# A change to a kernel

A Trainium2 kernel in raw Bass. Each change is traced through the code before it is run; then its result is given, and at the end why.

## The inputs

From the reference program:

~~~python
D_MODEL = 1024
BATCH = 1
SEQ = 1024
DEPTH = 1
DEC_BATCH = 8
DEC_SEQ = 4
PAST_LEN = 8192
PAGE_SIZE = 128
HEAD_DIM = 64
N_HEADS = 8
D_ATTN = N_HEADS * HEAD_DIM
D_CONV = D_MODEL - D_ATTN
CONV_WIDTH = 3
WINDOWS = (128, 512, 2048)
DILATIONS = (1, 4, 16)
MAX_WINDOW = max(WINDOWS)
Q_BLOCK = 128
D_IN = 3 * D_ATTN + 3 * D_CONV
D_FF = -(-8 * D_MODEL // (3 * 256)) * 256
RMS_EPS = 1e-6
ATTN_SCALE = HEAD_DIM ** -0.5
NEG_INF = -1e30
kernel_name = "hymba_longnet_shortconv_step"
_drawn_inputs = setup_inputs
def setup_inputs(seed: int = 0) -> dict:
    key = jax.random.key(seed)
    ks = jax.random.split(key, 16)
    f32 = jnp.float32
    n_buf = min(MAX_WINDOW, PAST_LEN)
    def nrm(k, shape, scale):
        return jax.random.normal(k, shape, f32) * scale
    return {
        'x_prompt': nrm(ks[0], (BATCH, SEQ, D_MODEL), 1.0),
        'x_sample': nrm(ks[1], (DEC_BATCH, DEC_SEQ, D_MODEL), 1.0),
        'state_attn_k': nrm(ks[2], (DEPTH, DEC_BATCH, n_buf, N_HEADS, HEAD_DIM), 1.0),
        'state_attn_v': nrm(ks[3], (DEPTH, DEC_BATCH, n_buf, N_HEADS, HEAD_DIM), 1.0),
        'state_conv': nrm(ks[4], (DEPTH, DEC_BATCH, CONV_WIDTH - 1, D_CONV), 1.0),
        'norm_mix_g': 1.0 + nrm(ks[5], (DEPTH, D_MODEL), 0.01),
        'w_in': nrm(ks[6], (DEPTH, D_MODEL, D_IN), D_MODEL ** -0.5),
        'w_conv': nrm(ks[7], (DEPTH, CONV_WIDTH, D_CONV), CONV_WIDTH ** -0.5),
        'w_out': nrm(ks[8], (DEPTH, D_ATTN + D_CONV, D_MODEL), (D_ATTN + D_CONV) ** -0.5),
        'norm_ffn_g': 1.0 + nrm(ks[9], (DEPTH, D_MODEL), 0.01),
        'w_gate': nrm(ks[10], (DEPTH, D_MODEL, D_FF), D_MODEL ** -0.5),
        'w_up': nrm(ks[11], (DEPTH, D_MODEL, D_FF), D_MODEL ** -0.5),
        'w_down': nrm(ks[12], (DEPTH, D_FF, D_MODEL), D_FF ** -0.5),
        'norm_final_g': 1.0 + nrm(ks[13], (D_MODEL,), 0.01),
    }
def setup_inputs(seed=0):
    import zlib
    import numpy as np
    out = dict(_drawn_inputs(seed))
    spreads = {}
    factors = {'norm_mix_g': 3.827,
     'norm_ffn_g': 39.864,
     'norm_final_g': 30.028,
     'state_attn_k': 2.942,
     'state_attn_v': 3.572}
    for name, (base, spread) in spreads.items():
        noise = np.random.default_rng([zlib.crc32(name.encode()), seed]).standard_normal(out[name].shape)
        drawn = base * np.exp(spread * noise) if base else spread * noise
        out[name] = __import__('jax').numpy.asarray(drawn.astype(out[name].dtype))
    for name, factor in factors.items():
        out[name] = (out[name] * factor).astype(out[name].dtype)
    return out
~~~

## The kernel

This version passes the check below. Parts that the changes do not touch are left out, as marked.

~~~python
from contextlib import ExitStack
import numpy as np
import concourse.bass as bass
from concourse import mybir
F32 = mybir.dt.float32
F32R = mybir.dt.float32r
I32 = mybir.dt.int32
I16 = mybir.dt.int16
ALU = mybir.AluOpType
ACT = mybir.ActivationFunctionType
AX = mybir.AxisListType
P = 128
D = 1024
KT = D // P
PROMPT = 1024
NB, NT = 8, 4
SAMP = NB * NT
TOK = PROMPT + SAMP
NC = 3
CH = TOK // NC
HEADS, HD = 8, 64
DA = HEADS * HD
PAST = 2048
FF = 2816
GROUPS = FF // (2 * P)
EPS = 1e-6
LN2, LN3 = float(np.log(2.0)), float(np.log(3.0))
MASKED = -1e30
SLOPE = [2.0 ** -(h + 1) for h in range(HEADS)]
FAR = 1536
KEYS = 4 * FAR // 16 + PAST - FAR
KBLK = KEYS // P
ROW = KEYS + SAMP
HALF = ROW // 2
QK_UNITS, V_UNITS, CONV_UNITS, OUT_UNITS, FFN_UNITS = 8, 4, 12, 8, 6 * GROUPS
UNITS = QK_UNITS + V_UNITS + CONV_UNITS + OUT_UNITS + FFN_UNITS
# ... lines 37 to 39 left out
RING = 3
STAGE = 2
PROWS = 4
QK_JOBS = QK_UNITS * NC
VT = PROMPT // P + 1
V_JOBS = 2 * VT
CONV_JOBS = CONV_UNITS * NC
IN_JOBS = QK_JOBS + V_JOBS + CONV_JOBS
def f32(ap):
    return ap.bitcast(F32)
def build(nc, xT, w, gains, taps, conv_state, state_k, state_v, yT, kT, v_out, conv_tail):
    with ExitStack() as ctx:
        def sb(name, shape, dt=F32):
            return ctx.enter_context(nc.sbuf_tensor(name, shape, dt))
        def sem(name):
            return ctx.enter_context(nc.semaphore(name))
# ... lines 56 to 62 left out
        with nc.sbuf_tensor("v_buf", [P, 2, 2048], F32) as v_buf:
# ... lines 64 to 92 left out
        with nc.sbuf_tensor("resid", [P, KT * TOK], F32) as resid:
# ... lines 94 to 126 left out
        ps = ctx.enter_context(nc.psum_tensor("ps", [P, 8, 512], F32))
        qk_d = nc.dram_tensor("qk_d", [8, P, 2, TOK], F32).ap()
        v_d = nc.dram_tensor("v_d", [HEADS, P, KT, P], F32).ap()
# ... lines 130 to 165 left out
        def norm_slot(which, i):
            return sq6[i % 6] if which == 0 else out32[:, 2 + i % 2, :]
        def cols(c):
            return slice(CH * c, CH * (c + 1))
        @block.sync
        def _(sp):
            def unit(u, slot=None):
                if slot is not None or u >= STAGE:
                    sp.wait_ge(w_split, 2 * (u - STAGE) + 2)
                s = u % STAGE if slot is None else slot
                sp.dma_start(w_stage[:, s, :], w[u]).then_inc(w_in[s], 16)
# ... lines 177 to 184 left out
            def load_keys(m):
                b, hp = divmod(m, 4)
                if m >= 2:
                    sp.wait_ge(s_scored, m - 1)
                sp.dma_start(k_ring[m % 2][:, :, SAMP * (1 - b):SAMP * (1 - b) + KEYS],
                             state_k[hp, :, 4 * b:4 * b + 4, :]).then_inc(k_ld[m % 2], 16)
            def load_values(n):
                b, i = divmod(n, KBLK)
                if n >= 2:
                    sp.wait_ge(s_pv, n - 1)
                sp.dma_start(v_ring[n % 2], state_v[i, :, 4 * b:4 * b + 4, :]).then_inc(v_ld[n % 2], 16)
            for u in range(QK_UNITS):
# ... lines 197 to 205 left out
                if u in FIRST_KEYS_BEHIND:
                    sp.wait_ge(y_done, NC * KT)
                    load_keys(FIRST_KEYS_BEHIND.index(u))
            for i in range(V_JOBS):
                j, vb, tt = QK_JOBS + i, i // VT, i % VT
# ... lines 211 to 222 left out
                if i in SCORES_BEHIND:
                    load_keys(SCORES_BEHIND.index(i) + 2)
            unit(15)
            sp.wait_ge(job_done, QK_JOBS + V_JOBS)
# ... lines 227 to 251 left out
            def load_head(hh, tile):
                r = slice(HD * hh, HD * hh + HD)
                s = st_in[hh]
                for half in range(2):
                    d = slice(HD * half, HD * half + HD)
                    sp.dma_start(f32(st_q[hh][d]), qk_d[tile, r, half, 0:PROMPT]).then_inc(s, 16)
                    sp.dma_start(f32(st_khi[hh][d]), qk_d[4 + tile, r, 0, 0:PROMPT]).then_inc(s, 16)
                    sp.dma_start(f32(st_klo[hh][d]), qk_d[4 + tile, r, 1, 0:PROMPT]).then_inc(s, 16)
                sp.dma_start(f32(st_v[hh]), v_d[2 * tile + hh]).then_inc(s, 16)
# ... lines 261 to 291 left out
        def _(pool):
# ... lines 293 to 297 left out
            def split(u, slot, stage, arrived, released, hi=None, lo=None):
                pool.wait_ge(w_in[stage], arrived)
                if released is not None:
                    pool.wait_ge(job_done, released)
                    pool.tensor_tensor(gate_cell[:, 0:1], ones[:, 0:1], ones[:, 0:1], ALU.mult)
                hi, lo = (w_hi[:, slot, :], w_lo[:, slot, :]) if hi is None else (hi, lo)
                pool.tensor_copy(hi, w_stage[:, stage, :]).then_inc(w_split, 1)
                pool.wait_ge(w_split, 2 * u + 1)
                pool.tensor_tensor(lo, w_stage[:, stage, :], f32(hi), ALU.subtract).then_inc(w_split, 1)
            def straight(u):
                if u in (CONV0 - 1, FFN0 + 3, UNITS - 1):
                    split(u, None, u % STAGE, 16 * (u // STAGE + 1), None, last_hi, last_lo)
                    return
                before = FFN0 if u == FFN0 + 6 else u - RING
                split(u, u % RING, u % STAGE, 16 * (u // STAGE + 1), jobs_through(before) if u >= RING else None)
# ... lines 313 to 328 left out
            def conv_low(p):
                pool.wait_ge(conv_hi, p + 1)
                pool.tensor_tensor(pair_lo[:, p, :], acc_c, f32(pair_hi[:, p, :]), ALU.subtract).then_inc(conv_lo, 1)
            for u in range(3, OUT0 + 1):
                straight(u)
                if u >= CONV0 + 5 and (u - CONV0 - 5) % 3 == 0:
                    conv_low((u - CONV0 - 5) // 3)
            conv_low(3)
            def normalise(it, s):
                it, back, s = lagged(it, s)
                n = P * (s % KT + 1)
                if s % KT >= POOL_TILE:
                    pool.wait_ge(rec_done, 16 * it + s + 1 - 16 * back)
                    pool.tensor_tensor(prow[s % PROWS][:, 0:n], prow[s % PROWS][:, 0:n],
                                       row_rec[:, s % 4:s % 4 + 1].broadcast_to([P, n]),
                                       ALU.mult).then_inc(pool_normed, 1)
            def tick(it, s, first=False, last=False):
                if in_range(s - 1, first, last):
                    normalise(it, s - 1)
# ... lines 348 to 353 left out
            def hidden_low(it, u):
                g, half = lows_behind(u)
                if g is None:
                    return
                for i in range(NC * half, NC * half + NC):
                    f, c = divmod(i, NC)
                    pool.wait_ge(hid_hi, 12 * it + 6 * g + i + 1)
                    pool.tensor_tensor(pair_lo[:, 2 * (g % 2) + f, cols(c)], silu[:, f, cols(c)],
                                       f32(pair_hi[:, 2 * (g % 2) + f, cols(c)]), ALU.subtract).then_inc(hid_lo, 1)
# ... lines 363 to 383 left out
        def _(pe):
            def unit_ready(u):
                pe.wait_ge(w_split, 2 * u + 2)
            def three_pass(out, unit_slot, k, wcols, rhs_hi, rhs_lo, first, last):
                w = (last_hi, last_lo) if unit_slot is None else (w_hi[:, unit_slot], w_lo[:, unit_slot])
                hi, lo = w[0][:, wcols], w[1][:, wcols]
                pe.matmul(out, hi, rhs_hi, start=first, stop=False)
                pe.matmul(out, hi, rhs_lo, start=False, stop=False)
                return pe.matmul(out, lo, rhs_hi, start=False, stop=last)
            def tile_job(bank, c, slot):
                for k in range(KT):
                    mm = three_pass(ps[:, bank, 0:CH], slot, k, slice(P * k, P * k + P),
                                    act_hi[:, k, cols(c)], act_lo[:, k, cols(c)], k == 0, k == KT - 1)
                mm.then_inc(job_done, 1)
# ... lines 398 to 424 left out
            def sample_turn(b):
                first, own = SAMP * (1 - b), KEYS * b
                pe.wait_ge(s_exped, b + 1)
                for i in range(KBLK):
                    mm = pe.transpose(ps[:, 6 + i // 4, P * (i % 4):P * (i % 4) + P],
                                      s_row[:, first + P * i:first + P * i + P], ident[:, :])
                pe.transpose(ps[0:SAMP, 7, 384:512], s_row[:, own:own + SAMP], ident[:, :]).then_inc(s_turned, 1)
            def sample_own_values(b):
                pe.wait_ge(s_copied, 3 * b + 3)
                if b:
                    pe.wait_ge(s_kept, 1)
                for j in range(4):
                    pe.matmul(ps[32 * j:32 * j + 32, 5, :], s_turn[0:SAMP, 7, 32 * j:32 * j + 32], v_s[:, :],
                              start=True, stop=False)
            def sample_values(n):
                b, i = divmod(n, KBLK)
                pe.wait_ge(v_ld[n % 2], 16 * (n // 2 + 1))
                for j in range(4):
                    mm = pe.matmul(ps[32 * j:32 * j + 32, 5, :], s_turn[:, i, 32 * j:32 * j + 32], v_ring[n % 2][:, j, :],
                                   start=False, stop=(i == KBLK - 1))
                mm.then_inc(s_pv, 1)
            def sample_channels(b):
                pe.wait_ge(s_weighed, b + 1)
                for n in range(4):
                    mm = pe.matmul(ps[:, 5, 16 * n:16 * n + 16], o_b[:, P * n:P * n + P], sel_t[:, :],
                                   start=True, stop=True)
                mm.then_inc(s_chan, 1)
            for i in range(V_JOBS):
# ... lines 453 to 467 left out
                if i in SCORES_BEHIND:
                    sample_scores(SCORES_BEHIND.index(i))
            def conv_bank_free(cj):
                if cj < 0:
                    pe.wait_ge(job_copied, QK_JOBS + 12 + conv_bank(cj) + 1)
                    return
                p, r = divmod(cj, 9)
                pe.wait_ge((h_copied, c_used, b_used)[r // NC], NC * p + r % NC + 1)
            for cj in range(CONV_JOBS):
# ... lines 477 to 486 left out
                if cj in VALUES_BEHIND:
                    sample_values(VALUES_BEHIND.index(cj))
                for m in range(4):
                    if cj == LATE_SCORES_BEHIND[m]:
# ... lines 491 to 497 left out
                if cj in LATE_VALUES_BEHIND:
                    sample_values(KBLK + LATE_VALUES_BEHIND.index(cj))
                if cj == 31:
                    sample_channels(1)
# ... lines 502 to 504 left out
            def scores(it, s):
                it, back, s = lagged(it, s)
                hh, i = divmod(s, KT)
                if i == 0:
                    pe.wait_ge(st_in[hh], 112 * it + 112 * (1 - back))
                if not (is_first(it, back) and s < 2):
                    pe.wait_ge(biased, 16 * it + s - 1 - 16 * back)
                q = st_q[hh][:, P * i:P * i + P]
                for half, width in score_blocks(i):
                    kc = slice(512 * half, 512 * half + width)
                    out = ps[:, 2 * (s % 2) + half, 0:width]
                    pe.matmul(out, q, st_khi[hh][:, kc], start=True, stop=False)
                    mm = pe.matmul(out, q, st_klo[hh][:, kc], start=False, stop=True)
                mm.then_inc(scored, 1)
            def turn(it, s):
                it, back, s = lagged(it, s)
                if is_first(it, back) and s == 0:
                    pe.wait_ge(b_used, 12)
                    pe.wait_ge(s_kept, 2)
                done, per = (pool_normed, 2 * (KT - POOL_TILE)) if s % KT >= POOL_TILE else (normed, 2 * POOL_TILE)
                pe.wait_ge(done, per * it + norstd_through(s) - per * back)
                for f, (fs, bank, k0, nk) in enumerate(FILLS):
                    if fs != s:
                        continue
                    if not (is_first(it, back) and f < 3):
                        pe.wait_ge(pt_lo_done, 24 * it + f - 2 - 24 * back)
                    for k in range(nk):
                        mm = pe.transpose(ps[:, bank, P * k:P * k + P],
                                          prow[s % PROWS][:, P * (k0 + k):P * (k0 + k) + P], ident[:, :])
                    mm.then_inc(turned, 1)
            def values(it, s):
                it, back, s = lagged(it, s)
                u = s // 2
                hh, i = divmod(s, KT)
                pe.wait_ge(pt_lo_done, 24 * it + fills_through(s) - 24 * back)
                if not (is_first(it, back) and u == 0):
                    pe.wait_ge(o_sum, 8 * it + u - 8 * back)
                for k in range(i + 1):
                    qs = slice(P, 256) if k == i else slice(0, 256)
                    out = ps[:, 7, qs]
                    pe.matmul(out, st_v[hh][:, k, :], pts_hi[u % 2][:, k, qs], start=(k == 0), stop=False)
                    mm = pe.matmul(out, st_v[hh][:, k, :], pts_lo[u % 2][:, k, qs], start=False, stop=(k == i))
                mm.then_inc(pv_done, 1)
            def tick(it, s, first=False, last=False):
                if (s - VALUES_LAG) % 2 == 1 and in_range(s - VALUES_LAG, first, last):
                    values(it, s - VALUES_LAG)
                if in_range(s - TURN_LAG, first, last):
                    turn(it, s - TURN_LAG)
                if not last:
                    scores(it, s)
            for s in range(16):
                tick(0, s, first=True)
            for it in range(1, 4):
                for s in range(16):
                    tick(it, s)
            for s in range(LAST_TICKS):
                tick(4, s, last=True)
            pe.wait_ge(o_sum, 32)
            pe.wait_ge(mix_lo, 4 * HEADS)
            pe.wait_ge(s_mixed, 2)
            pe.wait_ge(conv_lo, 4)
            def sum_of_squares(which, c):
                pe.wait_ge((h_ss, last_ss)[which], chunk_end(which, c))
                if which == 0 and c == 2:
                    pe.wait_ge(mean_sq, NC + 1)
                bank = 6 + c % 2 if which == 0 else c
                pe.matmul(ps[:, bank, 0:CH], ones[:, :], ssum[:, cols(c)], start=True, stop=True).then_inc(ss_all, 1)
            for j, (n, c) in enumerate(OUT_ORDER):
                unit_ready(OUT0 + n)
                if j >= 6:
                    pe.wait_ge(h_done, j - 5)
                for k in range(KT):
                    hi, lo = (act_hi, act_lo) if k < 4 else (pair_hi, pair_lo)
                    mm = three_pass(ps[:, j % 6, 0:CH], (OUT0 + n) % RING, k, slice(P * k, P * k + P),
                                    hi[:, k % 4, cols(c)], lo[:, k % 4, cols(c)], k == 0, k == KT - 1)
                mm.then_inc(job_done, 1)
                if j in SUMS_BEHIND:
                    sum_of_squares(0, SUMS_BEHIND.index(j))
            def gate_up(it, g, first=False):
                if first:
                    for i, (n, c) in enumerate(FIRST_JOBS):
                        if n == 0:
                            pe.wait_ge(lo_done, LOWS + KT * (c + 1))
                        if n >= 2:
                            pe.wait_ge(silu_done, FIRST_GATES.index((n - 2, c)) + 1)
                        unit_ready(FFN0 + n)
                        tile_job(3 * (n % 2) + c, c, None if n == 3 else (FFN0 + n) % RING)
                        if i == 0:
                            sum_of_squares(0, 2)
                    return
                for n in range(4):
                    u = FFN0 + 6 * g - 2 + n
                    unit_ready(12 * it + u)
                    for c in range(NC):
                        if n >= 2:
                            pe.wait_ge(silu_done, 12 * it + 6 * g + 3 * (n - 2) + c + 1)
                        elif it == 0 and g == 1:
                            pe.wait_ge(hidden, FIRST_GATES.index((n, c)) + 1)
                        else:
                            pe.wait_ge(hidden, 12 * it + 6 * (g - 1) + 3 * n + c + 1)
                        tile_job(3 * (n % 2) + c, c, u % RING)
            def down(it, g, last=False):
                u0 = UNITS - 2 if last else FFN0 + 6 * (g + 1) + 2
                unit_ready(u0 + 1 if last else 12 * it + u0 + 1)
                pe.wait_ge(hid_lo, 12 * it + 6 * g + 6)
                if last:
                    pe.wait_ge(added, NC * KT * (GROUPS - 1))
                else:
                    pe.wait_ge(hidden, 12 * it + 6 * (g + 1) + 1)
                for i in range(NC * KT):
                    n, c = LAST_ORDER[i] if last else divmod(i, NC)
                    if i >= 2:
                        if last:
                            pe.wait_ge(h_done, NC * KT + i - 1)
                        else:
                            pe.wait_ge(added, 48 * it + 24 * g + i - 1)
                    for f in range(2):
                        hi, lo = (last_hi, last_lo) if last and f else (w_hi[:, (u0 + f) % RING], w_lo[:, (u0 + f) % RING])
                        hi, lo = hi[:, P * n:P * n + P], lo[:, P * n:P * n + P]
                        out = ps[:, 6 + i % 2, 0:CH]
                        x_hi, x_lo = (t[:, 2 * (g % 2) + f, cols(c)] for t in (pair_hi, pair_lo))
                        pe.matmul(out, hi, x_hi, start=(f == 0), stop=False)
                        pe.matmul(out, hi, x_lo, start=False, stop=False)
                        mm = pe.matmul(out, lo, x_hi, start=False, stop=(f == 1))
                    mm.then_inc(job_done, 1)
                    if last and i in LAST_SUMS_BEHIND:
                        sum_of_squares(1, LAST_SUMS_BEHIND.index(i))
                if last:
                    sum_of_squares(1, 2)
            gate_up(0, 0, first=True)
            for it in range(5):
                for g in (1, 2):
                    gate_up(it, g)
                    down(it, g - 1)
            down(5, 0, last=True)
        @block.scalar
        def _(act):
            def copy(out, in_):
                return act.activation(out, in_, ACT.Copy)
            def take_root(which, c):
                act.wait_ge(mean_sq, NC * which + c + 1)
                act.activation(rstd[:, cols(c)], rstd[:, cols(c)], ACT.Sqrt).then_inc(root, 1)
            def normal_hi(which, c):
                for k in range(KT):
                    i = KT * c + k
                    if which == 1 and c == NC - 1:
                        for _ in range(SILU_BEHIND.get(k, 0)):
                            next(first_silus)
                    act.wait_ge(y_done, NC * KT * which + i + 1)
                    copy(act_hi[:, k, cols(c)], norm_slot(which, i)).then_inc(hi_done, 1)
            for k in range(KT):
                act.wait_ge(x_in[k], 16)
                if k >= 2:
                    act.wait_ge(ss_done, k - 1)
                act.activation(sq[k % 2], res[:, k, :], ACT.Square).then_inc(sq_done, 1)
            for c in range(NC):
                take_root(0, c)
            for c in range(NC):
                normal_hi(0, c)
            for j in range(QK_JOBS + V_JOBS):
                act.wait_ge(job_done, j + 1)
                if j >= 2:
                    act.wait_ge(part_lo, j - 1)
                if rows_before(j):
                    act.wait_ge(rows_stored[j % 2], 16 * rows_before(j))
                if j < QK_JOBS:
                    copy(out32[:, j % 2, :], ps[:, j % 6, 0:CH]).then_inc(job_copied, 1)
                else:
                    i = j - QK_JOBS
                    m = P if i % VT < VT - 1 else SAMP
                    copy(out32[0:m, j % 2, 0:256], ps[0:m, i % 6, 0:256]).then_inc(job_copied, 1)
            def sample_exp(b):
                act.wait_ge(s_biased, b + 1)
                act.activation(s_row, s_row, ACT.Exp, scale=-1.0, bias=s_neg[:, b:b + 1],
                               accum_out=s_sum[:, b:b + 1]).then_inc(s_exped, 1)
            def sample_turned(b):
                act.wait_ge(s_turned, b + 1)
                if b:
                    act.wait_ge(s_pv, KBLK)
                else:
                    for c in range(2):
                        act.wait_ge(part_stored[c], 16 * PARTS_STORED[c])
                copy(s_turn[:, 0:4, :], ps[:, 6, :].rearrange("p (i r) -> p i r", i=4)).then_inc(s_copied, 1)
                copy(s_turn[:, 4:7, :], ps[:, 7, 0:384].rearrange("p (i r) -> p i r", i=3)).then_inc(s_copied, 1)
                copy(s_turn[0:SAMP, 7, :], ps[0:SAMP, 7, 384:512]).then_inc(s_copied, 1)
            def conv_gates(p):
                if p:
                    act.wait_ge(c_used, NC * p)
                else:
                    act.wait_ge(tables_done, 1)
                for c in range(NC):
                    cj = 9 * p + c
                    act.wait_ge(job_done, QK_JOBS + V_JOBS + cj + 1)
                    copy(h_c[:, cols(c)], ps[:, conv_bank(cj), 0:CH]).then_inc(h_copied, 1)
            def conv_high(p):
                act.wait_ge(b_used, NC * p + NC)
                copy(pair_hi[:, p, :], acc_c).then_inc(conv_hi, 1)
            sample_exp(0)
            conv_gates(0)
            sample_turned(0)
            conv_high(0)
            conv_gates(1)
            sample_exp(1)
            sample_turned(1)
            conv_high(1)
            conv_gates(2)
            conv_high(2)
            conv_gates(3)
            conv_high(3)
            def exponentials(it, s):
                act.wait_ge(biased, 16 * it + s + 1)
                n = P * (s % KT + 1)
                act.activation(prow[s % PROWS][:, 0:n], prow[s % PROWS][:, 0:n], ACT.Exp, scale=-1.0,
                               bias=row_neg[:, s % 4:s % 4 + 1],
                               accum_out=row_sum[:, s % 4:s % 4 + 1]).then_inc(exped, 1)
            def high(it, s):
                it, back, s = lagged(it, s)
                u = s // 2
                for f, (fs, bank, k0, nk) in enumerate(FILLS):
                    if fs != s:
                        continue
                    act.wait_ge(turned, 24 * it + f + 1 - 24 * back)
                    if not (is_first(it, back) and u < 2):
                        act.wait_ge(pv_done, 8 * it + u - 1 - 8 * back)
                    copy(pts_hi[u % 2][:, k0:k0 + nk, P * (s % 2):P * (s % 2) + P],
                         ps[:, bank, 0:P * nk].rearrange("p (k t) -> p k t", k=nk)).then_inc(pt_hi_done, 1)
            def lower_half(it, s):
                it, back, s = lagged(it, s)
                u = s // 2
                act.wait_ge(pv_done, 8 * it + u + 1 - 8 * back)
                if not (is_first(it, back) and u < 2):
                    act.wait_ge(o_sum, 8 * it + u - 1 - 8 * back)
                copy(o_low[u % 2], ps[HD:P, 7, 0:256]).then_inc(low_done, 1)
            def outputs(it, s):
                it, back, s = lagged(it, s)
                u = s // 2
                r = slice(HD * (u // 4), HD * (u // 4) + HD)
                act.wait_ge(o_sum, 8 * it + u + 1 - 8 * back)
                copy(act_hi[r, it - back, 256 * (u % 4):256 * (u % 4) + 256], o32[u % 2][r]).then_inc(mix_hi, 1)
            def tick(it, s, first=False, last=False):
                if not last:
                    exponentials(it, s)
                if (s - HALF_LAG) % 2 == 1 and in_range(s - HALF_LAG, first, last):
                    lower_half(it, s - HALF_LAG)
                if in_range(s - HIGH_LAG, first, last):
                    high(it, s - HIGH_LAG)
                if (s - MIX_LAG) % 2 == 1 and in_range(s - MIX_LAG, first, last):
                    outputs(it, s - MIX_LAG)
            for s in range(16):
                tick(0, s, first=True)
            with act.Fori(1, 4) as it:
                for s in range(16):
                    tick(it, s)
            for s in range(LAST_TICKS):
                tick(4, s, last=True)
            def square(which, j):
                n, c = H_ORDERS[which][j]
                act.wait_ge(h_done, NC * KT * which + j + 1)
                if j >= 6:
                    act.wait_ge((h_ss, last_ss)[which], j - 5)
                act.activation(sq6[j % 6], res[:, n, cols(c)], ACT.Square).then_inc(h_sq, 1)
            def first_silu():
                for i, (f, c) in enumerate(FIRST_GATES):
                    act.wait_ge(job_done, OUT_JOB0 + 24 + FIRST_JOBS.index((f, c)) + 1)
                    yield act.activation(silu[:, f, cols(c)], ps[:, 3 * f + c, 0:CH], ACT.Silu).then_inc(silu_done, 1)
            first_silus = first_silu()
            for j in range(NC * KT):
                square(0, j)
                if j in SUMS_BEHIND:
                    take_root(1, SUMS_BEHIND.index(j))
                    normal_hi(1, SUMS_BEHIND.index(j))
            take_root(1, 2)
            normal_hi(1, 2)
            def gates(it, g, first=False):
                job = 72 * it + FFN_JOB0 + 36 * g
                if first:
                    for _ in first_silus:
                        pass
                for i in range(0 if first else 6):
                    f, c = divmod(i, NC)
                    act.wait_ge(job_done, job + i + 1)
                    act.wait_ge(hid_lo, 12 * it + 6 * (g - 1) + i + 1)
                    act.activation(silu[:, f, cols(c)], ps[:, 3 * f + c, 0:CH], ACT.Silu).then_inc(silu_done, 1)
                for i in range(6):
                    f, c = divmod(i, NC)
                    act.wait_ge(hidden, FIRST_GATES.index((f, c)) + 1 if first else 12 * it + 6 * g + i + 1)
                    if not first:
                        act.wait_ge(job_done, job)
                    copy(pair_hi[:, 2 * (g % 2) + f, cols(c)], silu[:, f, cols(c)]).then_inc(hid_hi, 1)
            gates(0, 0, first=True)
            with act.Fori(0, 5) as it:
                for g in (1, 2):
                    gates(it, g)
            for j in range(NC * KT):
                square(1, j)
                if j - 1 in LAST_SUMS_BEHIND:
                    take_root(2, LAST_SUMS_BEHIND.index(j - 1))
            take_root(2, 2)
        @block.vector
        def _(dve):
            chain = Chain(dve, dve_chain)
            def count_steps(out, age, age_n, n_i, a, b, scale):
                yield chain(dve.tensor_scalar(n_i, age_n, 3, None, ALU.bitwise_and))
                yield chain(dve.tensor_scalar(b, n_i, 0.0, None, ALU.is_equal))
                yield chain(dve.scalar_tensor_tensor(a, age, 512.0, b, ALU.is_le, ALU.mult))
                yield chain(dve.scalar_tensor_tensor(a, age, 128.0, a, ALU.is_le, ALU.add))
                yield chain(dve.tensor_scalar(n_i, age_n, 15, None, ALU.bitwise_and))
                yield chain(dve.tensor_scalar(b, n_i, 0.0, None, ALU.is_equal))
                yield chain(dve.scalar_tensor_tensor(b, age, 2048.0, b, ALU.is_le, ALU.mult))
                yield chain(dve.tensor_tensor(a, a, b, ALU.add))
                yield chain(dve.scalar_tensor_tensor(a, age, 0.0, a, ALU.is_ge, ALU.mult))
                yield chain(dve.tensor_scalar(b, a, 0.0, MASKED * scale, ALU.is_equal, ALU.mult))
                yield chain(dve.tensor_scalar(out, a, 2.0, LN2 * scale, ALU.is_equal, ALU.mult))
                yield chain(dve.tensor_tensor(out, out, b, ALU.add))
                yield chain(dve.tensor_scalar(b, a, 3.0, LN3 * scale, ALU.is_equal, ALU.mult))
                yield chain(dve.tensor_tensor(out, out, b, ALU.add))
            def row_constants():
                chain(dve.tensor_scalar(row_i[:, 1:2], row_i[:, 0:1], 3, None, ALU.arith_shift_right))
                chain(dve.tensor_scalar(row_i[:, 2:3], row_i[:, 1:2], 3, None, ALU.bitwise_and))
                chain(dve.tensor_scalar(row_i[:, 3:4], row_i[:, 0:1], 7, None, ALU.bitwise_and))
                chain(dve.tensor_copy(row_f[:, 1:4], row_i[:, 1:4]))
                chain(dve.tensor_scalar(slope_i[:, :], row_f[:, 3:4], -2.0 ** 23, 129 * 2.0 ** 23, ALU.mult, ALU.add))
                chain(dve.tensor_scalar(slope_n[:, :], slope_i[:, :].bitcast(F32), -1.0, None, ALU.mult))
                chain(dve.tensor_scalar(head_mask[:, :, :], head_i, row_f[:, 3:4], None, ALU.is_equal))
                chain(dve.tensor_scalar(sel_t[:, :], col_i[:, :], row_f[:, 1:2], None, ALU.is_equal))
            def key_steps():
                token, turn = row_f[:, 1:2], row_f[:, 2:3]
                own = key_age.rearrange("p (n k) -> p n k", k=SAMP)[:, 0:30:29, :]
                ok = key_a.rearrange("p (n k) -> p n k", k=SAMP)[:, 0:30:29, :]
                yield chain(dve.tensor_scalar(key_age[:, SAMP:SAMP + KEYS], key_i[:, :], turn, None, ALU.add))
                yield chain(dve.tensor_scalar(own, own_i[:, :, :], token, None, ALU.add))
                yield chain(dve.tensor_scalar(ok, own, turn, None, ALU.is_le))
                yield chain(dve.scalar_tensor_tensor(own, own, 1.0, ok, ALU.add, ALU.mult))
                yield chain(dve.tensor_scalar(own, own, 1.0, None, ALU.subtract))
                yield chain(dve.tensor_copy(key_t, key_age))
                yield from count_steps(key_bias, key_age, key_t, key_n, key_a, key_b, 8.0)
                yield chain(dve.scalar_tensor_tensor(key_bias, key_age, slope_n[:, 0:1], key_bias, ALU.mult, ALU.add))
            def table_steps():
                yield from key_steps()
                yield from count_steps(count8, age_i[:, :], age_i[:, :], work[:, 2048:2560].bitcast(I16),
                                       work[:, 0:1024], work[:, 1024:2048], 8.0)
            def mean_square(which, c):
                if which == 0:
                    dve.wait_ge(ss_done, KT)
                else:
                    dve.wait_ge(ss_all, NC * (which - 1) + c + 1)
                bank = 6 + c % 2 if which == 1 else c
                dve.tensor_scalar(rstd[:, cols(c)], ps[:, bank, 0:CH], 1.0 / D, EPS, ALU.mult, ALU.add).then_inc(mean_sq, 1)
            def normal(which, c, k, dst):
                if k == 0:
                    dve.wait_ge(root, NC * which + c + 1)
                    chain(dve.reciprocal(rstd[:, cols(c)], rstd[:, cols(c)]))
                dve.scalar_tensor_tensor(dst, res[:, k, cols(c)], g_sb[:, which, k:k + 1], rstd[:, cols(c)],
                                         ALU.mult, ALU.mult).then_inc(y_done, 1)
            def norm(which, c):
                def low(i):
                    k = i % KT
                    if which == 0 and k % 2:
                        return
                    dve.wait_ge(hi_done, NC * KT * which + i + 1)
                    dve.tensor_tensor(act_lo[:, k, cols(c)], norm_slot(which, i), f32(act_hi[:, k, cols(c)]),
                                      ALU.subtract).then_inc(lo_done, 1)
                for k in range(KT):
                    i = KT * c + k
                    if which == 0 and i >= 6:
                        dve.wait_ge((lo_done, pool_lo)[k % 2], i // 2 - 2)
                    elif which and i >= 2:
                        dve.wait_ge(lo_done, LOWS + i - 1)
                    normal(which, c, k, norm_slot(which, i))
                    if k >= 1:
                        low(i - 1)
                low(KT * c + KT - 1)
# ... lines 877 to 879 left out
            for c in range(NC):
                norm(0, c)
            dve.memset(neg8slope[:, :], -8.0 * SLOPE[0])
            dve.wait_ge(made, 2)
# ... lines 884 to 886 left out
            def low_part(j, hi, lo, src, wait):
                dve.wait_ge(part_hi, wait)
                dve.tensor_tensor(lo, src, f32(hi), ALU.subtract).then_inc(part_lo, 1)
            def put_own(m):
                b, hp = divmod(m, 4)
                if m >= 2:
                    dve.wait_ge(s_scored, m - 1)
                dve.tensor_copy(k_ring[m % 2][:, :, KEYS * b:KEYS * b + SAMP],
                                k_s[:, hp, :].unsqueeze(1).broadcast_to([P, 4, SAMP])).then_inc(own_put, 1)
            his = 0
            for j in range(QK_JOBS + V_JOBS):
                dve.wait_ge(job_copied, j + 1)
                src, hl = out32[:, j % 2, :], out_hl[:, j % 2, :]
                if j < QK_JOBS:
                    n, c = QK_ORDER[j]
                    if c == NC - 1 and n < 4:
                        if n == 0:
                            dve.wait_ge(q_zeroed, 1)
# ... lines 905 to 911 left out
                else:
# ... lines 913 to 915 left out
                    hi, lo = parts[:, :, 0, :], parts[:, :, 1, :]
                if j >= QK_JOBS and tt == VT - 1:
                    dve.tensor_copy(v_s[:, 256 * vb:256 * vb + 256],
                                    out32[0:SAMP, j % 2, 0:256]).then_inc(part_lo, 1)
                else:
# ... lines 921 to 924 left out
                    low_part(j, hi, lo, src, his)
                next(tables, None)
                if j == QK_JOBS - 1:
                    dve.wait_ge(k_kept, 4)
                    put_own(0)
                    put_own(1)
                if j - QK_JOBS in SCORES_BEHIND:
                    put_own(SCORES_BEHIND.index(j - QK_JOBS) + 2)
            for _ in tables:
                pass
            dve.memset(u_c[:, 0:2], 0.0).then_inc(tables_done, 1)
            def sample_biased(b):
                dve.wait_ge(s_scored, 4 * b + 4)
                if b == 0:
                    for c in range(2):
                        dve.wait_ge(rows_stored[c], 16 * ROWS_STORED[c])
                else:
                    dve.wait_ge(s_turned, b)
                dve.tensor_tensor_reduce(
                    s_row.rearrange("p (a n) -> p a n", a=2), ps[:, 6:8, 0:HALF],
                    key_bias[:, SAMP * b:SAMP * b + ROW].rearrange("p (a n) -> p a n", a=2), -HD ** -0.5, 3e38,
                    ALU.add, ALU.min, s_neg[:, b:b + 1]).then_inc(s_biased, 1)
            def sample_weighed(b):
                dve.wait_ge(s_pv, KBLK * (b + 1))
                dve.wait_ge(s_scored, 8)
                chain(dve.reciprocal(s_rec[:, b:b + 1], s_sum[:, b:b + 1]))
                dve.scalar_tensor_tensor(o_b, ps[:, 5, :], s_rec[:, b:b + 1],
                                         head_mask[:, :, :].rearrange("p h d -> p (h d)"), ALU.mult,
                                         ALU.mult).then_inc(s_weighed, 1)
            def sample_kept(b):
                dve.wait_ge(s_chan, b + 1)
                dve.tensor_copy(o_s[:, :, 16 * b:16 * b + 16],
                                ps[:, 5, 0:64].rearrange("p (n t) -> p n t", n=4)).then_inc(s_kept, 1)
# ... lines 958 to 988 left out
            def conv_out(p):
                for c in range(NC):
                    cj = 9 * p + 2 * NC + c
                    dve.wait_ge(job_done, QK_JOBS + V_JOBS + cj + 1)
                    dve.tensor_tensor(acc_c[:, cols(c)], ps[:, conv_bank(cj), 0:CH], acc_c[:, cols(c)],
                                      ALU.mult).then_inc(b_used, 1)
            def head_bias(hh):
                chain(dve.scalar_tensor_tensor(bias_h[hh], age_i[:, :], neg8slope[:, 0:1], count8, ALU.mult, ALU.add))
                chain(dve.tensor_scalar(neg8slope[:, :], neg8slope[:, :], 0.5, None, ALU.mult))
# ... lines 998 to 1024 left out
            def reciprocals(it, s):
                it, back, s = lagged(it, s)
                dve.wait_ge(exped, 16 * it + s + 1 - 16 * back)
                dve.reciprocal(row_rec[:, s % 4:s % 4 + 1], row_sum[:, s % 4:s % 4 + 1]).then_inc(rec_done, 1)
            def biased_scores(it, s):
                hh, i = divmod(s, KT)
                n = P * (i + 1)
                dve.tensor_tensor_reduce(
                    prow[s % PROWS][:, 0:n],
                    ps[:, 2 * (s % 2):2 * (s % 2) + 2, :].rearrange("p a b -> p (a b)")[:, 0:n],
                    bias_h[hh][:, 896 - P * i:1024], -HD ** -0.5, 3e38, ALU.add, ALU.min,
                    row_neg[:, s % 4:s % 4 + 1]).then_inc(biased, 1)
            def normalise(it, s):
                it, back, s = lagged(it, s)
                n = P * (s % KT + 1)
                if s % KT >= POOL_TILE:
                    return
                dve.wait_ge(rec_done, 16 * it + s + 1 - 16 * back)
                dve.tensor_scalar(prow[s % PROWS][:, 0:n], prow[s % PROWS][:, 0:n], row_rec[:, s % 4:s % 4 + 1], None,
                                  ALU.mult).then_inc(normed, 1)
            def low_probs(it, s):
                it, back, s = lagged(it, s)
                u = s // 2
                for f, (fs, bank, k0, nk) in enumerate(FILLS):
                    if fs != s:
                        continue
                    dve.wait_ge(pt_hi_done, 24 * it + f + 1 - 24 * back)
                    qs = slice(P * (s % 2), P * (s % 2) + P)
                    dve.tensor_tensor(pts_lo[u % 2][:, k0:k0 + nk, qs],
                                      ps[:, bank, 0:P * nk].rearrange("p (k t) -> p k t", k=nk),
                                      f32(pts_hi[u % 2][:, k0:k0 + nk, qs]), ALU.subtract).then_inc(pt_lo_done, 1)
            def outputs(it, s):
                it, back, s = lagged(it, s)
                u = s // 2
                r = slice(HD * (u // 4), HD * (u // 4) + HD)
                if not (is_first(it, back) and u < 2):
                    dve.wait_ge(mix_lo, 8 * it + u - 1 - 8 * back)
                dve.wait_ge(low_done, 8 * it + u + 1 - 8 * back)
                dve.tensor_tensor(o32[u % 2][r], ps[0:HD, 7, 0:256], o_low[u % 2], ALU.add).then_inc(o_sum, 1)
            def mixed(it, s):
                it, back, s = lagged(it, s)
                u = s // 2
                r = slice(HD * (u // 4), HD * (u // 4) + HD)
                qs = slice(256 * (u % 4), 256 * (u % 4) + 256)
                dve.wait_ge(mix_hi, 8 * it + u + 1 - 8 * back)
                dve.tensor_tensor(act_lo[r, it - back, qs], o32[u % 2][r], f32(act_hi[r, it - back, qs]),
                                  ALU.subtract).then_inc(mix_lo, 1)
            def tick(it, s, first=False, last=False):
                if not last:
                    if s % KT == BIAS_TICK:
                        head_bias((s // KT + 1) % 2)
                    dve.wait_ge(scored, 16 * it + s + 1)
                    if not (first and s < PROWS):
                        back = 1 if s < PROWS else 0
                        dve.wait_ge(turned, 24 * it + fills_through((s - PROWS) % 16) - 24 * back)
                if in_range(s - 1, first, last):
                    reciprocals(it, s - 1)
                if not last:
                    biased_scores(it, s)
                if (s - SUM_LAG) % 2 == 1 and in_range(s - SUM_LAG, first, last):
                    outputs(it, s - SUM_LAG)
                if in_range(s - 1, first, last):
                    normalise(it, s - 1)
                if in_range(s - LOW_LAG, first, last):
                    low_probs(it, s - LOW_LAG)
                if (s - MIX_LOW_LAG) % 2 == 1 and in_range(s - MIX_LOW_LAG, first, last):
                    mixed(it, s - MIX_LOW_LAG)
            for s in range(16):
                tick(0, s, first=True)
            with dve.Fori(1, 4) as it:
                start = chain.loop(it - 1, HEAD_CHAIN, 3)
                for s in range(16):
                    tick(it, s)
                chain.end(start)
            for s in range(LAST_TICKS):
                tick(4, s, last=True)
            def add_product(which, j):
                n, c = H_ORDERS[which][j]
                dve.wait_ge(job_done, (OUT_JOB0, LAST_JOB0)[which] + j + 1)
                if which == 0:
                    dve.wait_ge(x2_in[n], 16)
                bank = j % 6 if which == 0 else 6 + j % 2
                dve.tensor_tensor(res[:, n, cols(c)], ps[:, bank, 0:CH], res[:, n, cols(c)],
                                  ALU.add).then_inc(h_done, 1)
            def add_squares(j):
                n, c = OUT_ORDER[j]
                dve.wait_ge(h_sq, j + 1)
                if n == 0:
                    dve.tensor_copy(ssum[:, cols(c)], sq6[j % 6]).then_inc(h_ss, 1)
                else:
                    dve.wait_ge(h_ss, OUT_ORDER.index((n - 1, c)) + 1)
                    dve.tensor_tensor(ssum[:, cols(c)], ssum[:, cols(c)], sq6[j % 6], ALU.add).then_inc(h_ss, 1)
            for j in range(NC * KT):
                add_product(0, j)
                if j >= 1:
                    add_squares(j - 1)
                if j in SUMS_BEHIND:
                    mean_square(1, SUMS_BEHIND.index(j))
                    norm(1, SUMS_BEHIND.index(j))
            add_squares(NC * KT - 1)
            mean_square(1, 2)
            norm(1, 2)
            def hidden_of(it, g, first=False):
                for i in range(6):
                    f, c = FIRST_GATES[i] if first else divmod(i, NC)
                    job = OUT_JOB0 + 24 + FIRST_JOBS.index((2 + f, c)) if first else 72 * it + FFN_JOB0 + 36 * g + 6 + i
                    dve.wait_ge(job_done, job + 1)
                    dve.wait_ge(silu_done, 12 * it + 6 * g + i + 1)
                    dve.tensor_tensor(silu[:, f, cols(c)], ps[:, 3 * f + c, 0:CH], silu[:, f, cols(c)],
                                      ALU.mult).then_inc(hidden, 1)
            hidden_of(0, 0, first=True)
            with dve.Fori(0, 5) as it:
                for g in (1, 2):
                    hidden_of(it, g)
                    for i in range(NC * KT):
                        n, c = divmod(i, NC)
                        dve.wait_ge(job_done, 72 * it + FFN_JOB0 + 36 * g + 12 + i + 1)
                        dve.tensor_tensor(res[:, n, cols(c)], ps[:, 6 + i % 2, 0:CH], res[:, n, cols(c)],
                                          ALU.add).then_inc(added, 1)
            tiles = []
            for j in range(NC * KT):
                add_product(1, j)
                if tiles:
                    normal(2, *tiles.pop(0))
                if j - 1 in LAST_SUMS_BEHIND:
                    c = LAST_SUMS_BEHIND.index(j - 1)
                    mean_square(2, c)
                    tiles += [(c, k, res[:, k, cols(c)]) for k in range(KT)]
            for tile in tiles:
                normal(2, *tile)
            mean_square(2, 2)
            for k in range(KT):
                normal(2, 2, k, res[:, k, cols(2)])
class Chain:
    def __init__(self, eng, sem):
        self.eng, self.sem, self.base, self.n = eng, sem, 0, 0
    def __call__(self, ins):
        ins.then_inc(self.sem, 1)
        self.n += 1
        self.eng.wait_ge(self.sem, self.base + self.n)
    def loop(self, it, per, turns):
        self.base, self.per, self.turns = it * per, per, turns
        return self.n
    def end(self, start):
        assert self.n - start == self.per, (self.n - start, self.per)
        self.base, self.n = 0, start + self.per * self.turns
QK_ORDER = [(n, c) for c in range(NC) for n in (0, 1)] + [(n, c) for n in range(2, QK_UNITS) for c in range(NC)]
OUT_ORDER = [(n, c) for n in range(OUT_UNITS - 3) for c in range(NC)] + [
    (n, c) for c in range(NC) for n in range(OUT_UNITS - 3, OUT_UNITS)]
LAST_ORDER = [(n, c) for c in range(NC) for n in range(KT)]
FIRST_GATES = [(f, c) for c in range(NC) for f in range(2)]
FIRST_JOBS = [(2 * kind + f, c) for cs in ((0, 1), (2,)) for kind in range(2) for c in cs for f in range(2)]
SILU_BEHIND = {0: 2, 2: 1, 5: 1}
H_ORDERS = [OUT_ORDER, LAST_ORDER]
CONV_RING = 5
FIRST_KEYS_BEHIND = [1, 2]
SCORES_BEHIND = [1, 2, 9, 14]
LATE_SCORES_BEHIND = [4, 4, 9, 12]
VALUES_BEHIND = [3, 5, 7, 9, 10, 11, 13]
LATE_VALUES_BEHIND = [19, 20, 21, 22, 23, 25, 26]
HEAD_CHAIN = 2 * 2
TURN_LAG, VALUES_LAG = 3, 5
HIGH_LAG, HALF_LAG, MIX_LAG = 1, 3, 4
LOW_LAG, SUM_LAG, MIX_LOW_LAG = 2, 4, 6
LAST_TICKS = MIX_LOW_LAG + 1
BIAS_TICK = 1
POOL_TILE = 2
OUT_JOB0 = IN_JOBS
FFN_JOB0 = OUT_JOB0 + 24 + 12 - 36
LAST_JOB0 = OUT_JOB0 + 24 + 12 + 36 * (GROUPS - 1)
LOWS = NC * KT // 2
SUMS_BEHIND = [18, 22]
LAST_SUMS_BEHIND = [11, 19]
def chunk_end(which, c):
    return max(j for j, (n, cc) in enumerate(H_ORDERS[which]) if cc == c) + 1
def jobs_through(u):
    if u < QK_UNITS:
        return QK_ORDER.index((u, NC - 1)) + 1
    if u < CONV0:
        return QK_JOBS + VT * ((u - QK_UNITS) // 2 + 1)
    if u < OUT0:
        return QK_JOBS + V_JOBS + NC * (u - CONV0 + 1)
    if u < FFN0:
        return IN_JOBS + OUT_ORDER.index((u - OUT0, NC - 1)) + 1
    if u < FFN0 + 4:
        return IN_JOBS + len(OUT_ORDER) + FIRST_JOBS.index((u - FFN0, NC - 1)) + 1
    g, s = divmod(u - FFN0 - 4, 6)
    base = OUT_JOB0 + 24 + 12 + 36 * g
    return base + (NC * (s + 1) if s < 4 else 36)
def lows_behind(u):
    if u in (FFN0 + 5, FFN0 + 6):
        return 0, u - FFN0 - 5
    g, s = divmod(u - FFN0 - 3, 6)
    return (g, s) if g >= 1 and s < 2 else (None, None)
def conv_bank(cj):
    return (cj + 4) % CONV_RING
def parts_before(j):
    return sum(1 for i in range(j % 2, j, 2) if not (i >= QK_JOBS and (i - QK_JOBS) % VT == VT - 1))
def rows_before(j):
    return sum(1 for i in range(j % 2, j, 2) if i >= QK_JOBS // 2)
PARTS_STORED = [parts_before(QK_JOBS + V_JOBS), parts_before(QK_JOBS + V_JOBS + 1)]
ROWS_STORED = [rows_before(QK_JOBS + V_JOBS), rows_before(QK_JOBS + V_JOBS + 1)]
def fills():
    out = []
    for s in range(2 * KT):
        i = s % KT
        if i < 4:
            out.append((s, 0, i + 1))
        else:
            out += [(s, 0, 4), (s, 4, i - 3)]
    return [(s, 4 + f % 3, k0, n) for f, (s, k0, n) in enumerate(out)]
FILLS = fills()
def lagged(it, s):
    return it, (1 if s < 0 else 0), s % 16
def is_first(it, back):
    return isinstance(it, int) and it - back == 0
def in_range(s, first, last):
    return s >= 0 if first else s < 0 if last else True
def norstd_through(s):
    return sum(1 for i in range(s + 1) if (i % KT >= POOL_TILE) == (s % KT >= POOL_TILE))
def fills_through(s):
    return sum(1 for f in FILLS if f[0] <= s)
def score_blocks(i):
    n = P * (i + 1)
    return [(0, max(256, n))] if n <= 512 else [(0, 512), (1, max(256, n - 512))]
def weight_units(w_in, w_out, w_gate, w_up, w_down):
    def tile(w, c):
        return w[:, c:c + P].reshape(KT, P, P).transpose(1, 0, 2).reshape(P, 1024)
    def wide(w, c, half):
        return w[512 * half:512 * half + 512, c:c + 256].reshape(4, P, 256).transpose(1, 0, 2).reshape(P, 1024)
    def gates(g):
        return [tile(w_gate, 256 * g), tile(w_gate, 256 * g + P), tile(w_up, 256 * g), tile(w_up, 256 * g + P)]
    def downs(g):
        return [w_down[256 * g + P * f:256 * g + P * f + P, :] for f in range(2)]
# ... lines 1259 to 1268 left out
def in_reach(state):
    rows = np.asarray(state)[0].reshape(NB, PAST, DA)
    far = rows[:, :FAR].reshape(NB, FAR // 16, 16, DA)[:, :, :NT].reshape(NB, FAR // 16 * NT, DA)
    return np.concatenate([far, rows[:, FAR:]], axis=1)
def kernel(x_prompt, x_sample, state_attn_k, state_attn_v, state_conv, norm_mix_g, w_in, w_conv, w_out,
# ... lines 1274 to 1291 left out
    args = [nc.dram_tensor(f"in_{n}", v.shape, F32, kind="ExternalInput").ap() for n, v in arrays.items()]
    args += [nc.dram_tensor(f"out_{n}", s, F32, kind="ExternalOutput").ap() for n, s in outs.items()]
# ... lines 1294 to 1305 left out
~~~

## The check

Each version is built for the chip and then run in the instruction-level simulator with its race detector on. The run must end, and the outputs must be finite and agree with the reference within bounds. A version can fail by a data race, a semaphore race, a deadlock, NaN or inf, wrong values, a read of memory that it has not written, or a refusal by the build. The simulator fills memory that was never written with NaN and refuses most reads of bytes that still belong to an earlier tile.

## Change 1, to the kernel above

~~~diff
--- before.py
+++ after.py
@@ -589,7 +589,7 @@
                             pe.wait_ge(silu_done, FIRST_GATES.index((n - 2, c)) + 1)
                         unit_ready(FFN0 + n)
                         tile_job(3 * (n % 2) + c, c, None if n == 3 else (FFN0 + n) % RING)
-                        if i == 0:
+                        if i == 4:
                             sum_of_squares(0, 2)
                     return
                 for n in range(4):
~~~

### Trace

1. The diff has one hunk, in the tensor engine's `gate_up(0, 0, first=True)`: `if i == 0:` becomes `if i == 4:`. It moves `sum_of_squares(0, 2)` from after the first entry of `FIRST_JOBS` to after the fifth. The call touches PSUM bank 6 + 2 % 2 = 6, reads `ones` and `ssum[:, cols(2)]`, waits on `h_ss` and `mean_sq`, and increments `ss_all`. No shape, operand or buffer changes.

2. Expansion of `FIRST_JOBS`: for `cs = (0, 1)`, kind 0 gives (0,0), (1,0), (0,1), (1,1), and kind 1 gives (2,0), (3,0), (2,1), (3,1). For `cs = (2,)` it gives (0,2), (1,2), (2,2), (3,2). So i = 4 is (2,0), the first up-projection job. `FIRST_GATES` starts (0,0), (1,0), (0,1).

3. Waits of PE before the moved call:
 - i = 0 is n = 0, c = 0: `lo_done` >= LOWS + 8.
 - i = 2 is n = 0, c = 1: `lo_done` >= LOWS + 16.
 - i = 1 and i = 3 have n = 1 and wait only on `unit_ready`.
 - i = 4 is n = 2: `pe.wait_ge(silu_done, FIRST_GATES.index((n - 2, c)) + 1)`, that is `silu_done` >= 1.
 The moved call comes only after this wait and its tile job.

4. Can the `lo_done` waits be met without the third sum? The low parts of chunks 0 and 1 come from `norm(1, 0)` and `norm(1, 1)`, which DVE runs behind j = 18 and j = 22. Their `mean_square` calls wait for `ss_all` >= 1 and >= 2. PE gives those in the output loop, under `if j in SUMS_BEHIND`, before `gate_up`. ACT supplies `take_root(1, 0)`, `take_root(1, 1)` and both `normal_hi` calls at the same points of its square loop. These two waits close, so PE can get through i = 0 to 3.

5. Who gives the first `silu_done`? The increment is in `first_silu()`, a generator, so nothing is issued until it is advanced. Its two consumers are `next(first_silus)` in `normal_hi` and `for _ in first_silus` in `gates(0, 0, first=True)`. In `normal_hi` the advance is guarded by `if which == 1 and c == NC - 1`, so the calls for chunks 0 and 1 issue no Silu. The first Silu is issued at k = 0 of `normal_hi(1, 2)`, with `SILU_BEHIND[0] = 2`.

6. What precedes it on ACT? The program has `take_root(1, 2)` and then `normal_hi(1, 2)`. `take_root(1, 2)` begins with `act.wait_ge(mean_sq, NC * which + c + 1)`, that is `mean_sq` >= 6. ACT's instruction stream stops there, since its wait stands ahead of the Silu in the same stream; the Trainium skill's ScalarE queue is strict FIFO ("PSUM — Partial Sum Buffer").

7. Who brings `mean_sq` to 6? DVE's `mean_square` calls add one each: three for which 0, then (1,0), (1,1), making 5. The sixth is `mean_square(1, 2)`, after `add_squares(NC * KT - 1)`. It starts with `dve.wait_ge(ss_all, NC * (which - 1) + c + 1)`, that is `ss_all` >= 3. Which 2 calls come much later on DVE.

8. Who brings `ss_all` to 3? Only `sum_of_squares` increments it. Two calls ran in the output loop, leaving 2. The third is `sum_of_squares(0, 2)`, now behind job i = 4. The calls with which 1 are in the last `down`, later still on PE.

9. Could an earlier place give any of these? Before the change, the call stood after i = 0, which has no `silu_done` wait, so the ring was open. Now it reads: PE waits `silu_done` >= 1 at i = 4; ACT waits `mean_sq` >= 6 before that Silu; DVE waits `ss_all` >= 3 before the sixth increment; PE issues the third `ss_all` increment after i = 4. The PE's reordering only pulls LDWEIGHTS ahead, and MATMULs stay in program order, so the sum cannot overtake. The ring closes on every schedule.

10. Remaining places: the call's own waits, `h_ss` >= `chunk_end(0, 2)` = 24 and `mean_sq` >= 4, would be met without trouble. Bank 6 is not used by `tile_job(3 * (n % 2) + c, ...)`, which spans banks 0 to 5, so no new conflict arises there before the stop. Counts of increments are unchanged.

11. Weighing: the four-link cycle among PE, ACT and DVE is certain and met at the fifth first-group job, ahead of any output of the FFN. No race or value fault was found that would come earlier. The forecast is that the run never ends and is reported as a deadlock.

Verdict before the run: it deadlocks (chance of passing: 2 in 100).

### Result

The version deadlocked.

~~~text
DeadlockException: Deadlock detected!
simulate(): machine quiescent with 21 timeline(s) still parked — deadlock:
  core 0 I-11282: parked on SemWait { wait: SyncWait { sync_type: semaphore, id: 164, ant_name: Some("mean_sq"), wait_mode: sem_ge_imm, wait_value: Some(6), wait_reg: None }, receive_overhead_ns: 8 }
  core 0 I-12886: parked on SemWait { wait: SyncWait { sync_type: semaphore, id: 139, ant_name: Some("ss_all"), wait_mode: sem_ge_imm, wait_value: Some(3), wait_reg: None }, receive_overhead_ns: 7 }
[cut]
~~~

## Trying a fix

Step 9 found this ring. In the cut message, I-11282 waiting for `mean_sq` 6 is ACT's `take_root(1, 2)`, and I-12886 waiting for `ss_all` 3 is DVE's `mean_square(1, 2)`. The sum must precede entry 4. Entry 1 also lost its cover for reusing bank 3.

~~~diff
--- before.py
+++ after.py
@@ -588,7 +588,9 @@
                         if n >= 2:
                             pe.wait_ge(silu_done, FIRST_GATES.index((n - 2, c)) + 1)
+                        if i == 1:
+                            pe.wait_ge(h_done, 22)
                         unit_ready(FFN0 + n)
                         tile_job(3 * (n % 2) + c, c, None if n == 3 else (FFN0 + n) % RING)
-                        if i == 4:
+                        if i == 3:
                             sum_of_squares(0, 2)
                     return
~~~

At `i == 3` the sum still runs later than before the change but precedes the first `silu_done` wait. Entry 1 overwrites bank 3, holding output job 21; `lo_done` of chunk 0 proves only `add_product(0, 18)`, so `h_done` >= 22 restores the cover formerly given by `h_ss` >= 24. Entries 2 and 3 follow `add_product(0, 22)`. The new wait needs no later PE work. Left-out buffer sharing is a small remaining risk. Chance of passing: 90 in 100.

The patched version passed the check.

The run confirms that the build is clean with both edits together; it was not run on a chip, and no run tests the `h_done` wait alone. The patch cures the ring by moving the sum ahead of entry 4, and it gives up one entry of the delay. The try was wrong that entry 1 had lost its cover for bank 3. Behind output job 22, `sum_of_squares(0, 1)` makes PE wait for `h_ss` >= `chunk_end(0, 1)` = 21. The 21st increment comes from `add_squares(20)`, which DVE runs after `add_product(0, 21)`. The wait for `h_done` >= 22 therefore adds no order that was missing, and the move to `i == 3` alone breaks the ring. "The sum must precede entry 4" holds only while the first Silu stays behind `take_root(1, 2)`. The printed code shows no other place to mend.

## Why change 1 failed

The rule is that an engine's waits hold everything later in its own stream. The code's program order gives the ring, and the skill's strict FIFO for ScalarE supports it. In the kernel before the change, `if i == 0:` put the third sum ahead of every `silu_done` wait.

The waits of a moved call may also guard a buffer. The sum waits for `h_ss` >= 24, which DVE reaches only after its last `add_product(0, j)`. Here entry 1 does not depend on that for bank 3, because the earlier sum's wait for `h_ss` >= 21 already puts it after `add_product(0, 21)`. A wait that moves with a call takes away only the cover that no remaining wait gives.

A chip would hang as well, because the ring lies in the semaphore waits themselves.

The trace in hindsight. The forecast was right. Steps 5 to 9 decided it, with step 9 joining the four links, and both printed waits match steps 6 and 7. The PE wait on `silu_done` is not in the shown part of the message. Step 7's three `mean_square` calls for which 0 stand in left-out lines; the printed waits of `take_root(0, c)`, up to `mean_sq` >= 3, agree with them.

Step 10 looked at the bank that the moved sum writes, and step 11 found no earlier race. Neither asked what the moved `h_ss` wait had covered, but their conclusions hold for banks 0 to 5. Entry 1 writes bank 3, and the wait for `h_ss` >= 21 in `sum_of_squares(0, 1)` already orders it after `add_product(0, 21)`'s read of output job 21.

To carry over. When a producing call is moved later in one engine's stream, list the waits it now stands behind. Follow each across the other engines to see whether its increment needs the moved call's own increment, including increments issued lazily from a generator. List also the lines that the call's own waits used to precede, and check what guards their buffers now, counting the earlier waits of the same stream and what each implies through the other engine's program order.
